# A change to a kernel

A Trainium2 kernel in raw Bass. Each change is traced through the code before it is run; then its result is given, and at the end why.

## The inputs

From the reference program:

~~~python
D_MODEL = 1024
BATCH = 1
SEQ = 512
DEPTH = 2
HEAD_DIM = 64
FOURIER_WIDTH = D_MODEL // 4
FOURIER_CH = HEAD_DIM
N_FOURIER_GROUPS = FOURIER_WIDTH // FOURIER_CH
ATTN_WIDTH = D_MODEL // 2
N_Q_HEADS = ATTN_WIDTH // HEAD_DIM
N_KV_HEADS = 2
KV_WIDTH = N_KV_HEADS * HEAD_DIM
MEM_WIDTH = D_MODEL // 4
N_MEM_HEADS = MEM_WIDTH // HEAD_DIM
N_MEM = 256
MIX_WIDTH = FOURIER_WIDTH + ATTN_WIDTH + MEM_WIDTH
IN_WIDTH = FOURIER_WIDTH + ATTN_WIDTH + 2 * KV_WIDTH + MEM_WIDTH
WINDOW = 128
BLOCK = 128
ROPE_THETA = 10000.0
D_FF = -(-8 * D_MODEL // (3 * 256)) * 256
EPS = 1e-6
NEG_INF = -1e30
D_FF_2 = 2816
NORM_EPS = 1e-6
LRU_WIDTH = 512
LRU_HEADS = 8
LRU_HEAD_DIM = LRU_WIDTH // LRU_HEADS
LRU_CONV_WIDTH = 4
LRU_C = 8.0
MLA_HEADS = 8
QK_NOPE_DIM = 64
QK_ROPE_DIM = 32
V_HEAD_DIM = 64
Q_LORA_RANK = 384
KV_LORA_RANK = 256
Q_BLOCK = 128
CONV_CH = 512
CONV_WIDTH = 31
N_BRANCH = 3
IN_A = 2 * LRU_WIDTH
IN_B = Q_LORA_RANK + KV_LORA_RANK + QK_ROPE_DIM
def setup_inputs(seed=0):
    out = dict(first_inputs(seed))
    for name, value in second_inputs(seed + 1).items():
        if name != "x":
            out[name + "_2"] = value
    return out
def setup_inputs(seed=0):
    import zlib
    import numpy as np
    out = dict(_drawn_inputs(seed))
    spreads = {}
    factors = {'sink': 8.0,
     'ffn1_norm_2': 8.0,
     'mix_norm_2': 4.463,
     'lru_conv_b_2': 2.886,
     'lru_b_gate_2': 25.369,
     'q_norm_2': 8.0,
     'kv_norm_2': 8.0,
     'conv_dw_b_2': 20.977,
     'conv_ln_g_2': 64.0,
     'conv_ln_b_2': 64.0,
     'conv_b_out_2': 47.665,
     'ffn2_norm_2': 8.0,
     'final_norm_2': 21.48,
     'b_in_2': 2.826}
    for name, (base, spread) in spreads.items():
        noise = np.random.default_rng([zlib.crc32(name.encode()), seed]).standard_normal(out[name].shape)
        drawn = base * np.exp(spread * noise) if base else spread * noise
        out[name] = __import__('jax').numpy.asarray(drawn.astype(out[name].dtype))
    for name, factor in factors.items():
        out[name] = (out[name] * factor).astype(out[name].dtype)
    return out
~~~

## The kernel

This version passes the check below. Parts that the changes do not touch are left out, as marked.

~~~python
from contextlib import ExitStack
import numpy as np
import concourse.bass as bass
from concourse import mybir
F32 = mybir.dt.float32
F32R = mybir.dt.float32r
I32 = mybir.dt.int32
ALU = mybir.AluOpType
ACT = mybir.ActivationFunctionType
P = 128
DEPTH = 2
SEQ = 512
D = 1024
DC = D // P
TC = SEQ // P
MEM = 256
FF = 2816
FC = FF // P
HEAD = 64
# ... lines 20 to 23 left out
LC = LRU // P
# ... lines 25 to 27 left out
QK = 96
PE_DIM = 32
CONV_TAPS = 31
LRU_TAPS = 4
IN_B = 1024
IN_C = IN_B + Q_RANK + KV_RANK + PE_DIM
# ... lines 34 to 52 left out
    at, columns = 0, {}
# ... lines 54 to 58 left out
    at = -(-at // P) * P
    columns["dw_w"] = (at, P)
    return columns, at // P + DEPTH
def rope_frequencies():
    half1 = HEAD // 2
# ... lines 64 to 70 stand in the diff
    m = np.zeros((n, n), np.float32)
    for r in range(n):
        base, j = r - r % (2 * half), r % (2 * half)
        if j < half:
            m[base + j + half, r] = -1.0
        else:
            m[base + j - half, r] = 1.0
    return m
CONSTS = {}
def constants():
    parts = []
    def add(name, a):
        wide = np.zeros((P, a.shape[1]), np.float32)
        wide[:a.shape[0]] = a
        CONSTS[name] = (sum(p.shape[1] for p in parts), a.shape[1])
        parts.append(wide)
    i = np.arange(P)
    add("ident", np.eye(P, dtype=np.float32))
    causal = np.where(i[None, :] <= i[:, None], 0.0, MASKED)
    add("causal", np.concatenate([np.zeros((P, 3 * P)), causal], axis=1))
    add("rot_pe", rotate_half(P, PE_DIM // 2))
# ... lines 92 to 104 stand in the diff
        add(name, np.kron(np.eye(2), m).astype(np.float32))
    return np.ascontiguousarray(np.concatenate(parts, axis=1).astype(np.float32))
def sequence_dft():
    n = np.arange(SEQ // 2)
    k = np.concatenate([np.arange(0, SEQ, 2), np.arange(1, SEQ, 2)])
    ang = 2 * np.pi * ((n[:, None] * k[None, :]) % SEQ) / SEQ
    return np.ascontiguousarray(
        (np.stack([np.cos(ang), np.sin(ang)], axis=1) / np.sqrt(SEQ)).astype(np.float32))
class Tally:
# ... lines 114 to 119 left out
    def apart(self, eng):
        if self.turn is not None:
            eng.sem_inc(self.carrier, 1)
    def one(self, name, by=1):
        self.n[name] = self.n.get(name, 0) + by
        return by
    def now(self, name):
        value = self.n.get(name, 0)
        if self.turn is not None and self.per_turn.get(name, 0):
            value = self.turn * self.per_turn[name] + value
        return value
    def next(self, name, by=1):
        self.one(name, by)
        return self.now(name)
    def turns(self, eng, first, end, per_turn, label):
        start = dict(self.n)
        eng.sem_inc(self.carrier, 1)
# ... lines 137 to 175 left out
def two_blocks(nc, t, out):
# ... lines 177 to 185 left out
    KB = 1024
    ident = place("ident", [P, P])
    ones = place("ones", [P, P])
# ... lines 189 to 200 left out
    rs = place("rs", [P, SEQ])
    BROADCASTS = top[0]
    rs_b = place("rs_b", [P, SEQ])
    final_gain = place("final_gain", [P, D], at=top[0])
    cosT = place("cosT", [P, SEQ])
    sinT = place("sinT", [P, SEQ])
    X = place("X", [P, 4, SEQ])
# ... lines 208 to 224 left out
    REGION_B = top[0]
# ... lines 226 to 259 left out
        at = {"S1": 2 * slot, "S4": 2 * slot + 1, "A22": 4}[name]
# ... lines 261 to 265 left out
        at = ("S1", "S4").index(name)
# ... lines 267 to 284 left out
    def in_b(name, shape, dt=F32):
        at = b1[0]
        b1[0] += 4 * int(np.prod(shape[1:]))
        assert b1[0] <= top[0]
        return place(name, shape, dt, at=at)
    mem_tok = place("mem_tok", [P, MEM // P, D], at=REGION_B)
    memT = place("memT", [P, DC, MEM], at=REGION_B + 8 * KB)
    y_mix = in_b("y_mix", [P, DC, SEQ])
    zfT = in_b("zfT", [P, 2, SEQ])
    qT = in_b("qT", [P, 4, SEQ])
    zkv = in_b("zkv", [P, 2, SEQ])
    kT = in_b("kT", [P, 2, SEQ])
    v_tok = in_b("v_tok", [P, TC, P])
    zmT = in_b("zmT", [P, 2, SEQ])
    kmT = in_b("kmT", [P, 2, MEM])
    vmT = in_b("vmT", [P, 2, MEM])
    vm_tok = in_b("vm_tok", [P, 2, 2 * P])
# ... lines 302 to 308 stand in the diff
    prob = in_b("prob", [P, 2, 4, 3 * P])
    third_prob = in_b("third_prob", [P, 4, 2 * P])
    b1[0] = REGION_B
    yc_hi = in_b("yc_hi", [P, LC, SEQ], F32R)
    yc_lo = in_b("yc_lo", [P, LC, SEQ], F32R)
    ya_hi = in_b("ya_hi", [P, LC, SEQ], F32R)
    ya_lo = in_b("ya_lo", [P, LC, SEQ], F32R)
    yb_hi = in_b("yb_hi", [P, LC, SEQ], F32R)
    yb_lo = in_b("yb_lo", [P, LC, SEQ], F32R)
    REGION_T = b1[0]
    gelu = in_b("gelu", [P, LC, SEQ])
    xa = in_b("xa", [P, LC, SEQ])
    sig = in_b("sig", [P, LC, 2, SEQ])
    lru_in = in_b("lru_in", [P, LC, SEQ])
# ... lines 323 to 369 left out
    with stack:
        G = [stack.enter_context(nc.psum_tensor(f"products{i}", [P, 2, SEQ], F32)) for i in range(2)]
        B4, B5, B6, B7 = (stack.enter_context(nc.psum_tensor(f"small{i}", [P, SEQ], F32)) for i in range(4))
        sems = {}
        def sem(name):
            sems[name] = stack.enter_context(nc.semaphore(name))
            return sems[name]
# ... lines 377 to 380 left out
        read_out = [sem("read_out0"), sem("read_out1")]
# ... lines 382 to 389 left out
        sin_done = sem("sin_done")
        x_ready = sem("x_ready")
        src_ready = sem("src_ready")
        ah_ready, al_ready = sem("ah_ready"), sem("al_ready")
        sq_ready, sq_used = sem("sq_ready"), sem("sq_used")
        totals_ready = sem("totals_ready")
        sum_ready = sem("sum_ready")
        pow_asked, pow_done = sem("pow_asked"), sem("pow_done")
        diag_ready, spread_read = sem("diag_ready"), sem("spread_read")
# ... lines 399 to 407 left out
        c11_ready, c21_ready, c22_ready = sem("c11_ready"), sem("c21_ready"), sem("c22_ready")
        tok_done, stat_ready, y_scaled, z_ready = (sem(n) for n in ("tok_done", "stat_ready", "y_scaled", "z_ready"))
# ... lines 410 to 415 stand in the diff
        row_read, chunks_read = sem("row_read"), sem("chunks_read")
        s_ready, m_ready, e_ready, p_ready = (sem(n) for n in ("s_ready", "m_ready", "e_ready", "p_ready"))
# ... lines 418 to 436 left out
        def col(name, l, c, last=P):
            first, step = columns[name]
            return params[0:last, l * step + first + c:l * step + first + c + 1]
# ... lines 440 to 443 left out
        window = window_quads(qT, kT, v_tok)
# ... lines 445 to 498 left out
        def wide(ap, n):
            return ap.unsqueeze(1).broadcast_to([ap.shape[0], n, ap.shape[-1]])
        @block.sync
        def _(sp):
# ... lines 503 to 507 left out
            def rows_of_parameters():
                sp.wait_ge(rows_zeroed, 1)
                for dst, src in other_rows:
                    sp.dma_start(dst, src).then_inc(other_rows_loaded, 16)
# ... lines 512 to 523 left out
            def head_unit(w, l, first, heads, width, nk):
# ... lines 525 to 527 left out
                src = t[w][l].rearrange("(k p) (h e) -> p k h e", p=P, e=width)
                at = 0
                for part in (slice(0, HEAD), slice(HEAD, width)):
                    n = heads * (part.stop - part.start)
                    for k in range(nk):
                        sp.dma_start(raw[:, s, at + k * n:at + (k + 1) * n].rearrange("p (h e) -> p h e", h=heads),
                                     src[:, k, first:first + heads, part]).then_inc(raw_loaded[s], 16)
# ... lines 535 to 604 left out
        def _(pe):
# ... lines 606 to 623 left out
            def piece(blocks, first=True, last=True, n=SEQ, fresh=False, hooks=None, signals=True, into=0, ends=False,
                      pairs=None, tell=None):
                s = (c.unit - 1) % 2
                pair = c.group % 2
                if first:
                    pe.wait_ge(read_out[pair], c.next(f"read_out{pair}"))
                order = [(b, k) for b, (_, terms) in enumerate(blocks) for k in range(len(terms))]
                if fresh or tell or pairs is not None:
                    order.sort(key=lambda at: at[1])
                for b, k in order:
                    m, terms = blocks[b]
                    at, hi, lo = terms[k]
                    if (b, k) in (hooks or {}):
                        hooks[b, k]()
                    if fresh:
                        if b == 0:
                            fresh_chunk(G[pair], blocks, k, s, n)
                        continue
                    if pairs is not None and b == 0 and k % 2 == 0:
                        pe.wait_ge(hl_ready, pairs + k // 2 + 1)
                    for q, (w, x) in enumerate(((w_hi, hi), (w_hi, lo), (w_lo, hi))):
                        mm = pe.matmul(G[pair][0:m, into + b, 0:n], w[:, s, at:at + m], x,
                                       start=(first or into > 0) and k == 0 and q == 0,
                                       stop=(last or ends) and k == len(terms) - 1 and q == 2)
                    if tell and (b, k) == (len(blocks) - 1, tell):
                        mm.then_inc(chunks_read, 1)
                if fresh:
                    mm = c.last
                if signals:
                    mm.then_inc(piece_done, 1)
                if last:
                    c.group += 1
# ... lines 656 to 661 left out
            def by_tokens(hi, lo, halves, before, last_stage=False):
                p = c.group % 2
                scaled = c.now("y_scaled")
# ... lines 665 to 689 left out
                banks = turned_banks(p)
# ... lines 691 to 723 left out
            def spread(n=SEQ):
                pe.wait_ge(diag_ready, c.next("diag_ready"))
                pe.matmul(B7[:, 0:n], ones[:], X[:, 1, 0:n], start=True, stop=True).then_inc(sum_ready, 1)
# ... lines 727 to 899 left out
            def all_read_out():
                for p in range(2):
                    pe.wait_ge(read_out[p], c.now(f"read_out{p}") + 1)
# ... lines 903 to 915 left out
            def first_unit():
# ... lines 917 to 919 left out
                pe.wait_ge(read_out[pair], c.next(f"read_out{pair}"))
                pe.wait_ge(hi_ready, 1)
                for k in range(DC):
                    pe.wait_ge(ah_ready, c.next("ah_ready"))
# ... lines 924 to 926 left out
                for k in range(DC):
                    pe.wait_ge(al_ready, c.next("al_ready"))
# ... lines 929 to 947 left out
            for l in range(DEPTH):
# ... lines 949 to 965 left out
                    beside[0, 4] = other_parameters
                full(hooks=beside)
# ... lines 968 to 984 stand in the diff
                    mm.then_inc(swap_ready, 1)
# ... lines 986 to 992 stand in the diff
                        for i, name in enumerate(("dft_cos", "dft_sin")):
# ... lines 994 to 1013 stand in the diff
                        if b == 0:
                            take_unit()
# ... lines 1016 to 1025 left out
                def fourier_tile(tc):
                    if tc:
                        pe.wait_ge(four_copied, c.next("four_copied"))
# ... lines 1029 to 1032 left out
                def fourier_rows(j, part):
                    if part == 0:
                        pe.wait_ge(four_copied, c.next("four_copied"))
# ... lines 1036 to 1047 left out
                def fill(i, part):
                    if i < 4:
                        fill_tile(a_hi, a_lo, i % 2, part)
                    elif i < 6:
                        if i == 4 and part == 0:
                            pe.wait_ge(al_ready, c.next("al_ready", DC))
# ... lines 1054 to 1060 left out
                    elif i == 6:
                        pe.wait_ge(swap_copied, c.next("swap_copied"))
                        pe.wait_ge(four_copied, c.next("four_copied"))
# ... lines 1064 to 1070 left out
                    elif i == len(quads) - 1 and part == 0:
                        pe.wait_ge(four_copied, c.next("four_copied"))
                        sum_groups(mix_totals[:1], columns=fill_bank)
                    elif i == len(quads) and part == 0:
                        spread_groups(mix_totals[:1], (B4[:],))
                        sum_groups(mix_totals[1:2])
                def score(i):
# ... lines 1078 to 1087 stand in the diff
                        if r >= 2:
                            mm.then_inc(s_ready, 1)
                n_turned = 0
# ... lines 1091 to 1096 stand in the diff
                        def turn(j):
                            tiles = prob_rows(i - 1)
                            for r in range(4):
                                mm = pe.transpose(turn_bank(n_turned + j)[:, r * P:(r + 1) * P], tiles[:, r, j * P:(j + 1) * P], ident[:])
                            mm.then_inc(t_ready, 1)
                        def product(j):
# ... lines 1103 to 1105 left out
                            for half in range(2):
                                mm = pe.matmul(out_bank[half * HEAD:(half + 1) * HEAD, 0:2 * P], qd["vs"][j][half],
# ... lines 1108 to 1130 left out
                def before(u, n, t, k):
# ... lines 1132 to 1139 left out
                    pe.wait_ge(al_ready, c.next("al_ready"))
# ... lines 1141 to 1143 left out
            for l in range(DEPTH):
# ... lines 1145 to 1180 left out
                pe.wait_ge(al_ready, c.next("al_ready", 2))
                def heads_piece(blocks, copied=False):
                    pair = c.group % 2
                    free = c.next(f"read_out{pair}")
                    if not copied:
                        pe.wait_ge(read_out[pair], free)
# ... lines 1187 to 1202 left out
                keys, values = slice(0, HEAD), slice(HEAD, P)
# ... lines 1204 to 1209 left out
                pe.matmul(B5[0:QK, :], rot_pe[0:QK, 0:QK], craw[0:QK, 5, :], start=True, stop=True).then_inc(rot_ready, 1)
                pe.wait_ge(al_ready, c.next("al_ready", 3))
                def rotated(u, beside):
                    pe.wait_ge(pe_copied, c.next("pe_copied"))
                    pe.matmul((B4[:], G[beside][:, 1, :])[u], rot_pe[:], X[:, u, :], start=True, stop=True).then_inc(rot_ready, 1)
# ... lines 1215 to 1284 left out
        def _(act):
# ... lines 1286 to 1305 left out
            def group_skipped():
                c.one(f"read_out{out_name()}")
            def square(src, n=SEQ, at_register=False):
                act.wait_ge(sq_used, c.now("sq_used"))
                if at_register:
                    c.apart(act)
                act.activation(X[:, 0, 0:n], src, ACT.Square).then_inc(sq_ready, 1)
                c.one("sq_used")
# ... lines 1314 to 1586 left out
            for dst, src in first_rows:
                act.dma_start(dst, src).then_inc(rows_loaded, 16)
            def sine(table, slot, tile=X):
                act.wait_ge(angle, c.next("angle"))
                act.activation(table[:], tile[:, slot, :], ACT.Sin).then_inc(sin_done, c.one("sin_done"))
            for i in range(FIRST_CHUNKS):
                act.wait_ge(turned, i + 1)
                act.activation(xT[:, i, :], (B4, B5, B6, B7)[i][:], ACT.Copy).then_inc(xt_first, 1)
# ... lines 1595 to 1597 left out
            for i in range(DC):
# ... lines 1599 to 1604 left out
                act.activation(a_hi[:, i, :], xT[:, i, :], ACT.Copy, scale=col("g_pre_mix", 0, i)).then_inc(ah_ready, 1)
            c.one("x_ready", DC)
            for l in range(DEPTH):
                if l == 0:
# ... lines 1609 to 1611 left out
                    act.activation(params[:, n_first:P], B5[:, n_first:P], ACT.Copy)
                    act.activation(params[:, P:n_param_tiles * P], B4[:, 0:(n_param_tiles - 1) * P], ACT.Copy).then_inc(turn_copied, 1)
# ... lines 1614 to 1616 left out
                if l == 0:
                    sine(sinT, 3, angles)
                    sine(cosT, 0, angles)
                group_skipped()
                for i in range(DC // 2):
                    act.wait_ge(swap_ready, c.next("swap_ready"))
                    act.activation(memT[:, 2 * i:2 * i + 2, :], B6[:], ACT.Copy).then_inc(swap_copied, 1)
# ... lines 1624 to 1631 stand in the diff
                act.activation(v_tok[:], B6[:], ACT.Copy).then_inc(swap_copied, 1)
                act.wait_ge(four_ready, c.next("four_ready"))
# ... lines 1634 to 1641 stand in the diff
                    if c.fouriers >= TC:
                        dst = y_mix[:, c.fouriers - TC, :].rearrange("p (n two) -> p two n", two=2)
                        src = fill_bank.rearrange("p (two n) -> p two n", two=2)
                    act.activation(dst, src, ACT.Copy).then_inc(four_copied, 1)
# ... lines 1646 to 1661 left out
                for i in range(len(quads) + 1):
# ... lines 1663 to 1676 left out
                    if i == 9:
                        act.wait_ge(o_used, c.next("o_used", last_window))
                        for chunk in GROUPS[0]:
                            act.activation(mix_squares[chunk], y_mix[:, chunk, :], ACT.Square).then_inc(sq_ready, 1)
                    if i in (6, 7, 9, 10):
                        fourier_copy()
                    if i == 11:
                        act.wait_ge(four_copied, c.next("four_copied", 3 + TC))
                        for chunk in GROUPS[1]:
                            act.activation(mix_squares[chunk], y_mix[:, chunk, :], ACT.Square).then_inc(sq_ready, 1)
# ... lines 1687 to 1692 left out
                for n, i in enumerate(mix_order):
                    if n == 2:
                        act.wait_ge(o_used, c.next("o_used", len(quads) - last_window))
                        for chunk in GROUPS[2]:
                            act.activation(mix_squares[chunk], y_mix[:, chunk, :], ACT.Square).then_inc(sq_ready, 1)
                    act.wait_ge(src_ready, c.next("src_ready"))
                    act.activation(a_hi[:, i, :], X[:, 2 + n % 2, :], ACT.Copy).then_inc(ah_ready, 1)
# ... lines 1700 to 1710 left out
            for l in range(DEPTH):
                ffn("ffn1_norm", l, False, between=(positions, lambda: sine(sinT, 3), lambda: sine(cosT, 0), softplus), next_gain=("mix_norm", l), early=l > 0)
                def conv_gate(j):
                    group_read()
                    c.apart(act)
                    act.activation(X[:, 3, :], X[:, 3, :], ACT.Sigmoid, bias=col("b_c", l, LC + j)).then_inc(bias_done, 1)
# ... lines 1717 to 1719 left out
                for j in range(4):
# ... lines 1721 to 1723 left out
                    for b in range(2):
                        i = 2 * j + b
                        dst = lru_in[:, i, :] if j < 2 else gelu[:, i - LC, :]
                        act.activation(dst, X[:, 2 + b, :], ACT.Identity if j < 2 else ACT.Gelu_apprx_tanh,
                                       bias=col("b_a", l, i)).then_inc(bias_done, 1)
                for i in range(LC):
                    for j, name in enumerate(("b_r", "b_i")):
                        act.wait_ge(gates_ready, c.next("gates_ready"))
                        c.apart(act)
                        act.activation(sig[:, i, j, :], (B4, B5, B6, B7)[i % 2 * 2 + j][:], ACT.Sigmoid,
                                       bias=col(name, l, i)).then_inc(sig_ready, 1)
# ... lines 1735 to 1743 left out
                def high_of_lru(i):
                    act.wait_ge(v_ready, c.next("v_ready"))
                    act.activation(ya_hi[:, i, :], gelu[:, i, :], ACT.Copy).then_inc(ah_ready, 1)
# ... lines 1747 to 1877 left out
        def _(dve):
            c = Tally("vector")
            def settled():
                dve.wait_ge(dve_step, c.now("dve_step"))
            def stepped(ins):
                ins.then_inc(dve_step, c.one("dve_step"))
# ... lines 1884 to 1889 left out
            def piece():
                dve.wait_ge(piece_done, c.next("piece_done"))
            def group():
                p = c.group % 2
                c.group += 1
                return p
# ... lines 1896 to 1898 left out
            def taken(ins, p):
                ins.then_inc(read_out[p], c.one(f"read_out{p}"))
            def scaled(dst, p, r, n=SEQ, blocks=2):
                taken(dve.tensor_tensor(dst, G[p][:, 0:blocks, 0:n], wide(r[:, 0:n], blocks), ALU.mult), p)
# ... lines 1903 to 1905 left out
            def add_square(n=SEQ, tile=0):
                dve.wait_ge(sq_ready, c.next("sq_ready"))
                dve.tensor_tensor(X[:, 1, 0:n], X[:, 1, 0:n], X[:, tile, 0:n], ALU.add).then_inc(sq_used, c.one("sq_used"))
# ... lines 1909 to 1951 left out
            def group_totals(groups, squares, signals=True):
                chunks = sum(groups, ())
# ... lines 1954 to 1981 left out
            def by_tokens(halves, gain, l, next_gain):
# ... lines 1983 to 2003 left out
                banks = turned_banks(p)
# ... lines 2005 to 2014 left out
            def last_tokens(scale):
                first, second = token_banks(c.group % 2)
                def add(i, half):
                    dst = out_tok[:, i, half * SEQ:(half + 1) * SEQ]
                    dve.scalar_tensor_tensor(dst, (first, second)[half][i], scale, dst, ALU.mult, ALU.add).then_inc(
                        x_added, c.one("x_added"))
# ... lines 2021 to 2347 left out
            def rope_reduced(parts, tile=X, first=True):
                src = tile[:, 1, :] if first else tile[:, 3, :]
                for part in parts:
                    stepped(dve.scalar_tensor_tensor(tile[:, 3, :], tile[:, 2, :], -part, src, ALU.mult, ALU.add))
                    settled()
                    src = tile[:, 3, :]
            def rope_angle_of_sine(tile=X):
                dve.tensor_scalar(tile[:, 3, :], tile[:, 3, :], 3.1415925, -3.1415925, ALU.min, ALU.max).then_inc(angle, c.one("angle"))
            def rope_angle_of_cosine(tile=X):
# ... lines 2357 to 2359 left out
                dve.tensor_scalar(tile[:, 0, :], tile[:, 2, :], float(np.pi / 2), None, ALU.add).then_inc(angle, c.one("angle"))
# ... lines 2361 to 2395 left out
            def second_table():
                rope_angle_of_cosine()
                dve.wait_ge(sin_done, c.next("sin_done", 2))
            dve.wait_ge(pool_step, 2)
            dve.memset(rows[:], 0.0).then_inc(rows_zeroed, 1)
            dve.memset(ones[:], 1.0).then_inc(sq_used, c.one("sq_used"))
            dve.memset(tiny[:, 0, :], 0.0).then_inc(read_out[0], c.one("read_out0"))
            dve.memset(tiny[:, 4, :], 0.0).then_inc(read_out[1], c.one("read_out1"))
# ... lines 2404 to 2406 left out
            for i in range(FIRST_CHUNKS, DC):
                dve.wait_ge(turned, i + 2)
                dve.tensor_copy(xT[:, i, :], (B4, B5, B6, B7)[i % 4][:]).then_inc(xt_copied, 1)
# ... lines 2410 to 2412 left out
            for l in range(DEPTH):
# ... lines 2414 to 2424 left out
                    rope_angle_of_sine(angles)
                    rope_angle_of_cosine(angles)
# ... lines 2427 to 2487 stand in the diff
                           kmT[:, 0, :], kmT[:, 1, :], vmT[:, 0, :], vmT[:, 1, :])[n]
                    width, scales = (SEQ, rs) if n < 4 else (MEM, rs_b)
                    dve.tensor_tensor(dst, fill_bank[:, 0:width], scales[:, 0:width], ALU.mult).then_inc(
                        fill_read, c.one("fill_read"))
                    if n < 2:
# ... lines 2493 to 2495 left out
                        stepped(dve.tensor_tensor(folded[:, n, SEQ // 2:SEQ], early, late_half, ALU.subtract))
# ... lines 2497 to 2502 left out
                def maxima_of(i):
# ... lines 2504 to 2519 left out
                    else:
                        below = minus_sinks[:, bass.ds(l * WINDOW_HEADS + qd["sink"], 4)]
                        stepped(dve.scalar_tensor_tensor(stats[:, 3, four], stats[:, 0, four], -HEAD ** -0.5, below,
                                                         ALU.mult, ALU.min))
                        settled()
                        negated = dve.tensor_tensor(stats[:, 2, four], stats[:, 3, four], below, ALU.subtract)
                    negated.then_inc(m_ready, 1)
                for i in range(len(quads) + 1):
# ... lines 2528 to 2532 left out
                        if i >= 2:
                            out_evict(i - 2)
# ... lines 2535 to 2541 stand in the diff
                        fill_evict(n_fill)
                    if i == 12:
# ... lines 2544 to 2556 left out
                            scaled_row = dve.tensor_scalar(tile, tile, stats[:, 2, s:s + 1], None, ALU.mult)
                        scaled_row.then_inc(p_ready, c.one("p_ready"))
                    if i == 10:
# ... lines 2560 to 2565 stand in the diff
                        group_roots(GROUPS[:1], mix_squares, columns=fill_bank)
                c.one("t_ready", sum(qd["n"] // P for qd in quads[-3:]))
                dve.wait_ge(t_ready, c.now("t_ready"))
                dve.wait_ge(p_ready, c.now("p_ready"))
                def normal(n, bank):
                    i = mix_order[n]
                    if n >= 2:
                        dve.wait_ge(al_ready, c.now("al_ready"))
                    dve.scalar_tensor_tensor(X[:, 2 + n % 2, :], y_mix[:, i, :], col("g_grp", l, i), bank[:],
                                             ALU.mult, ALU.mult).then_inc(src_ready, c.one("src_ready"))
                def low(n):
                    i = mix_order[n]
                    low_of(a_lo[:, i, :], X[:, 2 + n % 2, :], a_hi[:, i, :], "al_ready")
                    c.one("al_ready")
                dve.wait_ge(al_ready, c.now("al_ready"))
                dve.wait_ge(sum_ready, c.next("sum_ready"))
# ... lines 2582 to 2594 left out
                dve.wait_ge(sum_ready, c.next("sum_ready"))
# ... lines 2596 to 2602 left out
                dve.wait_ge(sum_ready, c.next("sum_ready"))
# ... lines 2604 to 2610 left out
            for l in range(DEPTH):
# ... lines 2612 to 2617 left out
                def conv_taps(count):
                    for _ in range(min(count, len(todo))):
                        i, k = todo.pop(0)
                        w = params[:, bass.ds(l * per31 + (at31 + k * LC + i), 1)]
                        late = CONV_TAPS - 1 - k
# ... lines 2623 to 2633 left out
                def short_conv(i):
                    at, per = columns["conv4_w"]
                    for k in reversed(range(LRU_TAPS)):
                        w = params[:, bass.ds(l * per + (at + k * LC + i), 1)]
                        late = LRU_TAPS - 1 - k
# ... lines 2639 to 2750 left out
                dve.tensor_tensor(X[turn, 2, :], B5[turn, :], sinT[turn, :], ALU.mult).then_inc(rot_used, c.one("rot_used"))
# ... lines 2752 to 2760 left out
                    dve.tensor_tensor(X[:, 2 - 2 * u, :], product, sinT[:], ALU.mult).then_inc(rot_used, c.one("rot_used"))
# ... lines 2762 to 2803 left out
                def last_queries():
                    turned_queries(1, range(1, 4))
                    dve.wait_ge(rope_ready, c.now("rope_ready"))
# ... lines 2807 to 2818 left out
                for j in range(DC // 2):
# ... lines 2820 to 2828 left out
                    for b in range(2):
# ... lines 2830 to 2835 left out
                        dve.wait_ge(read_out[p], c.now(f"read_out{p}"))
# ... lines 2837 to 2844 left out
                for j in range(0, DC // 2, 2):
                    for half in range(2):
# ... lines 2847 to 2850 left out
                        if j == 0 and half == 0:
                            dve.wait_ge(sum_ready, c.next("sum_ready"))
# ... lines 2853 to 2858 left out
                    for half in range(2):
# ... lines 2860 to 2864 left out
                        for b in range(2):
                            done = dve.scalar_tensor_tensor(gates[:, b, :], G[p][:, b, :], col("conv_b_out", l, two.start + b),
# ... lines 2867 to 2870 left out
                        dve.wait_ge(read_out[p], c.now(f"read_out{p}"))
# ... lines 2872 to 2878 left out
                for j in range(4):
# ... lines 2880 to 2884 left out
                    dve.wait_ge(read_out[p], c.now(f"read_out{p}"))
# ... lines 2886 to 2889 left out
        def _(pool):
# ... lines 2891 to 2914 left out
            for dst, src in gain_rows:
                pool.dma_start(dst, src).then_inc(gain_rows_loaded, 16)
            for l in range(DEPTH):
# ... lines 2918 to 2921 left out
                for name, tile in c1.items():
# ... lines 2923 to 2925 left out
                pool.wait_ge(wf_zeroed, c.next("wf_zeroed"))
                c.apart(pool)
# ... lines 2928 to 2934 stand in the diff
                c.one("fill_done", 4)
                c.one("x_ready", DC)
# ... lines 2937 to 2942 left out
            for l in range(DEPTH):
# ... lines 2944 to 2959 left out
                pool.dma_start(kv_head[HEAD:QK, :, :],
                               craw[HEAD:QK, 5, :].unsqueeze(1).broadcast_to([PE_DIM, MLA_HEADS, SEQ])).then_inc(keys_landed, 16)
# ... lines 2962 to 2966 left out
def row_copies(t, rows, columns):
# ... lines 2968 to 2975 left out
    for name, n in counts.items():
        first, step = columns[name]
        if name != "dw_w":
            dst = rows[first % P:first % P + DEPTH * n, first // P, :]
# ... lines 2980 to 2988 left out
        for l in range(DEPTH):
            at = first + l * step
            dst = rows[at % P:at % P + n, at // P, :]
            if name in biases:
                src = t["b_in_2"][l, biases[name]:biases[name] + n * P].rearrange("(c p) -> c p", p=P)
            elif name == "b_kpe":
                dst = dst[:, 0:QK]
                src = t["b_in_2"][l:l + 1, IN_C - QK:IN_C]
            elif name in ("b_r", "b_i"):
                half = HEAD * (name == "b_i")
                dst = dst.rearrange("c (t e) -> c t e", t=2)
                src = t["lru_b_gate_2"][l, :, half:half + HEAD].rearrange("(c t) e -> c t e", t=2)
            else:
                assert name == "dw_w"
                src = t["conv_dw_w_2"][l].rearrange("k (c p) -> (k c) p", p=P)
# ... lines 3004 to 3026 left out
~~~

## The check

Each version is built for the chip and then run in the instruction-level simulator with its race detector on. The run must end, and the outputs must be finite and agree with the reference within bounds. A version can fail by a data race, a semaphore race, a deadlock, NaN or inf, wrong values, a read of memory that it has not written, or a refusal by the build. The simulator fills memory that was never written with NaN and refuses most reads of bytes that still belong to an earlier tile. The race detector takes semaphore waits and drains, with what follows from them, as order. Queue order serves between TensorE's matmuls and transposes, except in the row-tile case below; on another engine it does not order a compute instruction's write after an earlier compute instruction's read, whatever the distance. It also counts as data races, when nothing orders them, two engines on one PSUM bank and 32-partition quadrant, reads included; two matmuls from different row tiles of one tiling mode into one bank and quadrant; and two Pool instructions in which different Q7 cores both read or both write the same 16 partitions, the cores being counted from each operand's start partition. A wait on an engine's compute instruction covers its earlier compute instructions. Most reads of SBUF or PSUM bytes last written under another tensor's name are refused, padding included.

## Change 1, to the kernel above

~~~diff
--- before.py
+++ after.py
@@ -64,7 +64,7 @@
     f1 = np.exp(np.float32(-np.log(10000.0)) * np.arange(half1, dtype=np.float32) * np.float32(2.0 / HEAD))
     f2 = np.float32(10000.0) ** (-np.arange(0, PE_DIM, 2, dtype=np.float32) / np.float32(PE_DIM))
     out = np.zeros((P, 2), np.float32)
-    out[:, 0] = np.tile(f1.astype(np.float32), P // half1)
+    out[:, 0] = np.tile(np.concatenate([-f1, f1]).astype(np.float32), P // HEAD)
     out[:, 1] = np.tile(f2.astype(np.float32), 2 * P // PE_DIM)
     return out
 def rotate_half(n, half):
@@ -92,13 +92,6 @@
     add("freq", rope_frequencies())
     before = np.where(i[None, :] >= i[:, None], 0.0, MASKED)
     add("window", np.concatenate([before, np.zeros((P, P)), causal], axis=1))
-    rot = rotate_half(P, HEAD // 2)
-    add("rot_q", rot)
-    for j in range(2):
-        dup = np.zeros((P, P), np.float32)
-        dup[HEAD * j + i % HEAD, i] = 1.0
-        add(f"dup{j}", dup)
-        add(f"rot_k{j}", dup @ rot)
     n = np.arange(HEAD)
     ang = 2 * np.pi * ((n[:, None] * n[None, :]) % HEAD) / HEAD
     for name, m in (("dft_cos", np.cos(ang) / 8.0), ("dft_sin", -np.sin(ang) / 8.0)):
@@ -302,7 +295,8 @@
     wf = in_b("wf", [P, 2, P])
     mf = in_b("mf", [P, 2, 2, P])
     c1 = {name: in_b("c_" + name, [P, CONSTS[name][1]])
-          for name in ("window", "rot_q", "dup0", "rot_k0", "dup1", "rot_k1", "dft_cos", "dft_sin")}
+          for name in ("window", "dft_cos", "dft_sin")}
+    k_swap = in_b("k_swap", [P, SEQ])
     m_hi = in_b("m_hi", [P, DC, MEM], F32R)
     m_lo = in_b("m_lo", [P, DC, MEM], F32R)
     angles = place("angles", [P, 4, SEQ], at=b1[0])
@@ -410,6 +404,9 @@
         mem_loaded, c1_loaded, wf_zeroed, wf_loaded, dft_loaded = (
             sem(n) for n in ("mem_loaded", "c1_loaded", "wf_zeroed", "wf_loaded", "dft_loaded"))
         rot_ready, rot_used, rope_ready = sem("rot_ready"), sem("rot_used"), sem("rope_ready")
+        k_scaled, q_scaled, k_roped = sem("k_scaled"), sem("q_scaled"), sem("k_roped")
+        k_swapped, q_swapped = sem("k_swapped"), sem("q_swapped")
+        k_landed = [sem(f"k_landed{j}") for j in range(2)]
         swap_ready, swap_copied = sem("swap_ready"), sem("swap_copied")
         even_read, pe_copied = sem("even_read"), sem("pe_copied")
         four_ready, four_copied = sem("four_ready"), sem("four_copied")
@@ -968,17 +965,11 @@
                 c.one("swap_copied")
                 def evicted(pair):
                     pe.wait_ge(read_out[pair], c.now(f"read_out{pair}") + 1)
-                def keys(j):
-                    for bank, name in ((B4, f"dup{j}"), (B5, f"rot_k{j}")):
-                        if j:
-                            pe.wait_ge(rot_used, c.next("rot_used"))
-                        pe.matmul(bank[:], c1[name][:], zkv[:, 0, :], start=True, stop=True).then_inc(rot_ready, 1)
                 first_pair = c.group % 2
                 def first_keys():
                     pe.wait_ge(c1_loaded, c.next("c1_loaded", 16 * len(c1)))
                     pe.wait_ge(turn_copied, 2)
                     pe.wait_ge(read_out[first_pair], c.now(f"read_out{first_pair}"))
-                    keys(0)
                     pe.wait_ge(swap_copied, c.now("swap_copied"))
                     for j in range(TC):
                         mm = pe.transpose(B6[:, j * P:(j + 1) * P], zkv[:, 1, j * P:(j + 1) * P], ident[:])
@@ -986,7 +977,6 @@
                 def during_queries():
                     c.one("sq_used", DC)
                     sum_channels(MEM)
-                    keys(1)
                     pe.wait_ge(swap_copied, c.next("swap_copied"))
                     pe.wait_ge(wf_loaded, c.next("wf_loaded", 32))
                     for j in range(2):
@@ -994,20 +984,12 @@
                             at = (2 * j + i) * P
                             mm = pe.matmul(B6[:, at:at + P], c1[name][:], wf[:, j, :], start=True, stop=True)
                     mm.then_inc(four_ready, 1)
-                    rotated_queries(0)
                 spare = 1 - c.group % 2
-                def rotated_queries(first):
-                    pe.wait_ge(read_out[spare], c.next(f"read_out{spare}"))
-                    for i in range(2):
-                        pe.matmul(G[spare][:, i, :], c1["rot_q"][:], qT[:, first + i, :],
-                                  start=True, stop=True).then_inc(rot_ready, 1)
                 full(hooks={(0, 3): first_keys, (1, 3): during_queries})
-                spread(MEM)
-                evicted(1 - spare)
-                rotated_queries(2)
+                pe.wait_ge(diag_ready, c.next("diag_ready"))
+                pe.wait_ge(read_out[spare], c.now(f"read_out{spare}") + 1)
+                pe.matmul(G[spare][:, 0, 0:MEM], ones[:], X[:, 1, 0:MEM], start=True, stop=True).then_inc(sum_ready, 1)
                 pe.wait_ge(four_copied, c.now("four_copied") + 1)
-                pe.wait_ge(spread_read, c.next("spread_read"))
-                pe.wait_ge(rot_used, c.next("rot_used", 2))
                 c.group += 1
                 def fill_tile(hi, lo, b, part, parts=2, n=SEQ):
                     if part == 0:
@@ -1078,10 +1060,9 @@
                     qd = quads[i]
                     if i:
                         pe.wait_ge(m_ready, c.next("m_ready"))
-                    if i == 0:
-                        pe.wait_ge(rope_ready, c.next("rope_ready", 4))
-                    if i == TC:
-                        pe.wait_ge(rope_ready, c.next("rope_ready", 2))
+                    if i in (0, TC):
+                        pe.wait_ge(rope_ready, c.next("rope_ready"))
+                        pe.wait_ge(k_landed[i // TC], c.next(f"k_landed{i // TC}", 32))
                     for r in (0, 2, 1, 3):
                         q, k = qd["rows"][r]
                         mm = pe.matmul(score_banks[r][:, 0:qd["n"]], q, k, start=True, stop=True)
@@ -1091,6 +1072,10 @@
                 for i in range(len(quads) + 1):
                     if i <= ahead_from:
                         score(i)
+                    if i == 0:
+                        evicted(1 - spare)
+                    if i == 1:
+                        pe.wait_ge(spread_read, c.next("spread_read"))
                     if i:
                         qd = quads[i - 1]
                         blocks = qd["n"] // P
@@ -1624,8 +1609,11 @@
                 act.wait_ge(swap_copied, c.next("swap_copied", DC // 2))
                 c.apart(act)
                 for i in range(DC):
+                    act.wait_ge(sq_used, c.now("sq_used") - min(i, 1))
+                    act.activation(X[:, 0, i % 2 * MEM:(i % 2 + 1) * MEM], memT[:, i, :], ACT.Square).then_inc(sq_ready, 1)
+                    c.one("sq_used")
+                for i in range(DC):
                     act.activation(m_hi[:, i, :], memT[:, i, :], ACT.Copy, scale=col("g_mem", l, i)).then_inc(ah_ready, 1)
-                    square(memT[:, i, :], MEM)
                 unit_done()
                 group_skipped()
                 act.wait_ge(swap_ready, c.next("swap_ready"))
@@ -1634,8 +1622,7 @@
                 act.activation(mf[:], B6[:], ACT.Copy).then_inc(four_copied, 1)
                 unit_done()
                 group_skipped()
-                c.one(f"read_out{c.group % 2}")
-                group_skipped()
+                c.group += 1
                 def fourier_copy():
                     act.wait_ge(four_ready, c.next("four_ready"))
                     dst, src = ab[:, c.fouriers % TC, :], fill_bank
@@ -2427,61 +2414,60 @@
                 piece()
                 split_lo()
                 inverse_rms(rs, D)
-                scaled(zkv[:], group(), rs)
+                def scaled_for_rope(dst, signal):
+                    p = group()
+                    scaled(dst, p, rs)
+                    dve.wait_ge(read_out[p], c.now(f"read_out{p}"))
+                    dve.sem_inc(signal, 1)
+                scaled_for_rope(zkv[:], k_scaled)
+                piece()
+                scaled_for_rope(qT[:, 0:2, :], q_scaled)
                 begin_sum()
                 for i in range(DC):
-                    dve.wait_ge(ah_ready, c.next("ah_ready"))
-                    dve.scalar_tensor_tensor(m_lo[:, i, :], memT[:, i, :], col("g_mem", l, i), m_hi[:, i, :].bitcast(F32),
-                                             ALU.mult, ALU.subtract).then_inc(al_ready, c.one("al_ready"))
-                    add_square(MEM)
-                if l == 0:
-                    dve.wait_ge(sin_done, c.next("sin_done", 2))
-                piece()
-                scaled(qT[:, 0:2, :], group(), rs)
-                def keys(j):
-                    dve.wait_ge(rope_ready, c.now("rope_ready"))
-                    dve.wait_ge(rot_ready, c.next("rot_ready", 2))
-                    dve.tensor_tensor(kT[:, j, :], B4[:], cosT[:], ALU.mult).then_inc(rot_used, c.one("rot_used"))
-                    dve.tensor_tensor(X[:, 2, :], B5[:], sinT[:], ALU.mult).then_inc(rot_used, c.one("rot_used"))
-                    dve.wait_ge(rot_used, c.now("rot_used"))
-                    dve.tensor_tensor(kT[:, j, :], kT[:, j, :], X[:, 2, :], ALU.add).then_inc(rope_ready, c.one("rope_ready"))
-                def queries(banks, first, done, between=None):
-                    dve.wait_ge(rope_ready, c.now("rope_ready"))
-                    dve.wait_ge(rot_ready, c.next("rot_ready", 2))
-                    for i in range(2):
-                        used = dve.tensor_tensor(X[:, 2 + i, :], banks[i], sinT[:], ALU.mult)
-                        if i:
-                            taken(used, done)
-                        else:
-                            stepped(used)
-                    for i in range(2):
-                        stepped(dve.tensor_tensor(qT[:, first + i, :], qT[:, first + i, :], cosT[:], ALU.mult))
-                    dve.wait_ge(read_out[done], c.now(f"read_out{done}"))
+                    dve.wait_ge(sq_used, c.now("sq_used"))
+                    dve.wait_ge(sq_ready, c.next("sq_ready"))
+                    dve.tensor_tensor(X[:, 1, 0:MEM], X[:, 1, 0:MEM], X[:, 0, i % 2 * MEM:(i % 2 + 1) * MEM],
+                                      ALU.add).then_inc(sq_used, c.one("sq_used"))
+                def memory_lows(chunks):
+                    for i in chunks:
+                        dve.wait_ge(ah_ready, c.next("ah_ready"))
+                        dve.scalar_tensor_tensor(m_lo[:, i, :], memT[:, i, :], col("g_mem", l, i),
+                                                 m_hi[:, i, :].bitcast(F32), ALU.mult, ALU.subtract).then_inc(
+                                                     al_ready, c.one("al_ready"))
+                def keys():
+                    if l == 0:
+                        dve.wait_ge(sin_done, c.next("sin_done", 2))
+                    dve.wait_ge(k_swapped, c.next("k_swapped", 16 * 4))
+                    stepped(dve.tensor_tensor(k_swap[:], k_swap[:], sinT[:], ALU.mult))
+                    stepped(dve.tensor_tensor(zkv[:, 0, :], zkv[:, 0, :], cosT[:], ALU.mult))
                     settled()
-                    for i in range(2):
-                        if i and between:
-                            between()
-                        dve.tensor_tensor(qT[:, first + i, :], qT[:, first + i, :], X[:, 2 + i, :],
-                                          ALU.add).then_inc(rope_ready, c.one("rope_ready"))
-                keys(0)
+                    dve.tensor_tensor(zkv[:, 0, :], zkv[:, 0, :], k_swap[:], ALU.add).then_inc(k_roped, 1)
+                def queries(first):
+                    q2, swapped = qT[:, first:first + 2, :], X[:, 2:4, :]
+                    dve.wait_ge(q_swapped, c.next("q_swapped", 16 * 4))
+                    stepped(dve.tensor_tensor(swapped, swapped, wide(sinT[:], 2), ALU.mult))
+                    stepped(dve.tensor_tensor(q2, q2, wide(cosT[:], 2), ALU.mult))
+                    settled()
+                    dve.tensor_tensor(q2, q2, swapped, ALU.add).then_inc(rope_ready, c.one("rope_ready"))
+                keys()
+                queries(0)
                 dve.wait_ge(sum_ready, c.next("sum_ready"))
                 dve.tensor_scalar(mean_sq[:, 0:MEM // P], B7[:, 0:MEM // P], 1.0 / D, EPS, ALU.mult, ALU.add).then_inc(pow_asked, 1)
                 split_lo()
-                keys(1)
                 dve.wait_ge(pow_done, c.next("pow_done"))
                 for i in range(MEM // P):
                     last = dve.tensor_scalar(X[:, 1, i * P:(i + 1) * P], ident[:], mean_sq[:, i:i + 1], None, ALU.mult)
                 last.then_inc(diag_ready, 1)
-                late = 1 - c.group % 2
-                def other_queries():
-                    piece()
-                    scaled(qT[:, 2:4, :], group(), rs)
-                queries((G[late][:, 0, :], G[late][:, 1, :]), 0, late, between=other_queries)
-                dve.wait_ge(sum_ready, c.next("sum_ready"))
-                dve.tensor_copy(rs_b[:, 0:MEM], B7[:, 0:MEM]).then_inc(spread_read, 1)
-                dve.wait_ge(spread_read, c.next("spread_read"))
+                dve.wait_ge(rope_ready, c.now("rope_ready"))
+                spare = 1 - c.group % 2
+                piece()
+                scaled_for_rope(qT[:, 2:4, :], q_scaled)
                 split_lo()
                 c.group += 1
+                def memory_roots():
+                    dve.wait_ge(sum_ready, c.next("sum_ready"))
+                    dve.tensor_copy(rs_b[:, 0:MEM], G[spare][:, 0, 0:MEM]).then_inc(spread_read, 1)
+                    dve.wait_ge(spread_read, c.next("spread_read"))
                 def fill_evict(n):
                     dve.wait_ge(fill_done, c.next("fill_done"))
                     dst = (zfT[:, 0, :], zfT[:, 1, :], zmT[:, 0, :], zmT[:, 1, :],
@@ -2535,7 +2521,9 @@
                     if score_with(i) is not None:
                         maxima_of(score_with(i))
                     if i == 0:
-                        queries((G[late][:, 0, :], G[late][:, 1, :]), 2, late)
+                        memory_roots()
+                    if i == 1:
+                        queries(2)
                     if i >= len(quads):
                         out_evict(i - 2)
                     for n_fill in {4: (4,), 5: (6,)}.get(i, ()):
@@ -2560,6 +2548,8 @@
                         group_totals(GROUPS[:1], mix_squares)
                     if i == ahead_from:
                         maxima_of(i + 1)
+                    if i in (0, 3):
+                        memory_lows(range(4) if i == 0 else range(4, DC))
                     if i in (2, 4, 5):
                         split_lo()
                     if i == 11:
@@ -2928,7 +2918,22 @@
                 for half in range(2):
                     pool.dma_start(wf[half * HEAD:(half + 1) * HEAD, :, half * HEAD:(half + 1) * HEAD],
                                    t["w_fourier"][bass.ds(l, 1), half::2].rearrange("o j c e -> c (o j) e")).then_inc(wf_loaded, 16)
+                def swapped_halves(dst, src, landed):
+                    for at in range(0, P, HEAD // 2):
+                        other = at ^ (HEAD // 2)
+                        pool.dma_start(dst[at:at + HEAD // 2], src[other:other + HEAD // 2]).then_inc(landed, 16)
+                pool.wait_ge(k_scaled, c.next("k_scaled"))
+                swapped_halves(k_swap[:], zkv[:, 0, :], k_swapped)
+                pool.wait_ge(q_scaled, c.next("q_scaled"))
+                swapped_halves(X[:, 2:4, :], qT[:, 0:2, :], q_swapped)
+                pool.wait_ge(k_roped, c.next("k_roped"))
+                for j in range(2):
+                    for half in range(2):
+                        pool.dma_start(kT[half * HEAD:(half + 1) * HEAD, j, :],
+                                       zkv[j * HEAD:(j + 1) * HEAD, 0, :]).then_inc(k_landed[j], 16)
                 inverse_roots(MEM // P)
+                pool.wait_ge(q_scaled, c.next("q_scaled"))
+                swapped_halves(X[:, 2:4, :], qT[:, 2:4, :], q_swapped)
                 pool.wait_ge(fill_done, c.next("fill_done", 4))
                 c.apart(pool)
                 pool.dma_start(dft[:], t["dft"].rearrange("(t p) i n -> p t i n", p=P)).then_inc(dft_loaded, 16)
~~~

### Trace

1. Hunks in order.
- `rope_frequencies`: column 0 becomes -f1, f1 per 64 rows.
- `constants`: drops rot_q, dup0/1, rot_k0/1.
- Layout: `c1` keeps three tiles; `k_swap` [P, 512] is added.
- Semaphores: k_scaled, q_scaled, k_roped, k_swapped, q_swapped, k_landed[2].
- PE: `keys` and `rotated_queries` go; the memory spread moves from B7 to `G[spare][:, 0]`.
- PE scores: one rope_ready plus k_landed at i = 0 and i = TC.
- PE loop: eviction wait at i = 0, spread_read wait at i = 1.
- ACT: squares first, alternating halves of X[:, 0]; then m_hi; one read_out count fewer in each of two places.
- DVE: new keys and queries; m_lo moves into the quad loop; memory_roots at i = 0, queries(2) at i = 1.
- Pool: three batches of four swap DMAs and four kT copies.

2. Sign. The old matrix has `m[base + j + half, r] = -1.0` for j < 32, so row r gets -x[r+32], and the other half gets +x[r-32]. New: the swap gives x[r^32] and sin(-f·pos) is negative on rows 0..31 of each 64. The products match. Cosine is even. Do negative angles survive the reduction? `rope_reduced` subtracts multiples, and `ALU.min, ALU.max` clamps on both sides; the rounding and the cosine fold are left out. The printed lines show nothing one-sided, and column 1 is unchanged.

3. Space. Five [P, 128] tiles go, 2560 bytes; `k_swap` takes 2048. Everything behind moves down 512 bytes, so the region shrinks. `c1_loaded` uses `16 * len(c1)`, which follows the three names.

4. Swap DMAs. at = 0, 32, 64, 96 reads other = 32, 0, 96, 64. Four DMAs of 16 make 64, matching `16 * 4`. Partitions come from dim 0 alone, shapes are [32, 512] and [32, 2, 512], and no cast occurs. Source readiness: `scaled` increments read_out, DVE waits for that count, then `dve.sem_inc(signal, 1)`. The Trainium skill's PSUM page warns that a sequencer increment is not a completion signal by itself; here the preceding wait on the instruction's own increment supplies the completion.

5. Keys. DVE waits for k_swapped before changing `k_swap` or zkv[:, 0], so the DMAs have finished reading and writing. Both products are stepped and `settled()` precedes the add, which increments k_roped. Pool waits, then copies zkv rows 64j..64j+63 into both halves of kT[:, j]. The removed dup matrix has `dup[HEAD * j + i % HEAD, i] = 1.0`: the same layout. Each k_landed[j] gets 32 per layer, exactly the PE wait, at i = 0 for j = 0 and i = 4 for j = 1. A partial completion cannot meet 32 in layer 0 or 64 in layer 1.

6. X[:, 2:4] is rewritten by the second query batch. Could it overtake queries(0)? DVE executes `dve.wait_ge(rope_ready, c.now("rope_ready"))` before the second q_scaled, and Pool waits for that. The final read of the first batch is therefore complete. In queries, q2 and X change only after q_swapped. `wide(sinT[:], 2)` is [P, 2, 512], the operand shape. rope_ready gets two increments per layer; PE consumes two.

7. Squares. With base B, ACT waits B at i = 0, B at i = 1, B+1 at i = 2, B+6 at i = 7. B+i-1 means adds 0..i-2 are complete, so half i%2 is free. DVE waits sq_used up to its last add and sq_ready for the square, which orders both the accumulation and its source. memT is 256 wide, and 2·256 fills the 512 slot.

8. read_out counts. Call the kv pair a; q01 uses 1-a and q23 uses a. Formerly 1-a had three releases per layer here (q01, two query steps); now one. PE loses two `c.next`, DVE two `taken`, ACT one `c.one` and one `group_skipped` count while keeping its `c.group += 1`. All drop by two. PE's spread waits `c.now(...) + 1`, the q01 eviction, without consuming it; the next user of that pair consumes it.

9. PSUM. With keys gone, B4 and B5 have no reader here, so the missing rot_used waits guard nothing. B7's sum is read by DVE before diag_ready, for which PE waits. B6 is covered by four_copied. `G[spare][:, 0]` is written after q01's eviction and read under sum_ready; PE waits spread_read at i = 1. Could score(0), or a fill at i = 0, touch a G bank too early? The lists `score_banks`, `turn_bank` and `fill_bank` are left out. The placement fits scores in B4..B7 and a fill in `G[1 - spare]`, but the page does not show it.

10. m_lo is delayed to i = 0 (chunks 0..3) and i = 3 (4..7), and reads memT. If b1 begins at REGION_B (unprinted), y_mix covers mem_tok and memT, with memT starting at 8 KiB, where y_mix chunk 4 begins. DVE evicts quads 0 and 1 at i = 2, 3. Quads 0..3 use the first key head; Fourier occupies chunks 0 and 1 by `y_mix[:, c.fouriers - TC, :]`, so these evictions would be chunks 2 and 3, bytes 4 to 8 KiB, outside memT. The second key head's chunks 4, 5 come from i = 6. Is the DVE write after the DVE read ordered? The lows increment al_ready, PE's fill 4 waits `c.next("al_ready", DC)`, and later PE products feed those evictions: a chain through PE. The quad-to-chunk map itself is left out.

11. Deadlock. PE's fill 4 needs lows from DVE's i = 3, which need ACT's m_hi and, ahead of them on DVE, that trip's waits on PE and ACT work that comes before fill 4. ACT's squares now wait for adds behind the q01 piece; ACT has already made the memT copies by then, and the kv split precedes the adds. PE's q23 hook needs these sums while DVE's keys and queries(0) need only Pool and, in layer 0, sin_done. Pool reaches inverse_roots after k_roped, which DVE signals before pow_asked; its second q_scaled wait follows pow_done. At i = 0 DVE makes memory_roots, which PE awaits only after score(1). No cycle appears.

12. Memory roots: rs_b is first used by fills 4 and later, after i = 0, and the copy waits on itself. G[spare] there equals PE's spare: DVE computes `1 - c.group % 2` before q23's group, giving 1-a, as on PE.

13. No fault follows from the printed lines. The riskiest access is m_lo's late read of memT beside y_mix, closed by the al_ready wait at fill 4 and the chunk addresses; next is the moved spread in G[spare], closed by spread_read at i = 1. Hidden bank lists leave some doubt. The forecast is a pass.

Verdict before the run: it passes the check (chance of passing: 76 in 100).

### Result

The version passed the check. It also gave the right result on a Trainium2 chip.

## Why change 1 passed

A near version failed with a data race:

~~~text
PsumBankConflict: PSUM bank conflict (core 0): PE WRITE(small2) and the earlier Activation READ(small2) both use PSUM bank 6, partitions 0-31, and nothing orders them: the earlier instruction is Activation instruction #55 and engine PE is only synchronized with Activation instructions through #54.
Prior Instruction I-21676 : ACT Activation wait:S[four_ready]>=1 out=[dt.float32@mf_110_set:[[512, 128], [1, 512]]] in=[dt.float32@small2_set:[[512, 128], [1, 512]], 0, 1, 0] func=ActivationFunctionType.Copy  update:S[four_copied]++1
[cut]
~~~

From that version to this one:

~~~diff
--- before.py
+++ after.py
@@ -990,4 +990,5 @@
                 pe.wait_ge(read_out[spare], c.now(f"read_out{spare}") + 1)
                 pe.matmul(G[spare][:, 0, 0:MEM], ones[:], X[:, 1, 0:MEM], start=True, stop=True).then_inc(sum_ready, 1)
+                pe.wait_ge(four_copied, c.now("four_copied") + 1)
                 c.group += 1
                 def fill_tile(hi, lo, b, part, parts=2, n=SEQ):
@@ -1075,5 +1076,4 @@
                         evicted(1 - spare)
                     if i == 1:
-                        pe.wait_ge(four_copied, c.now("four_copied") + 1)
                         pe.wait_ge(spread_read, c.next("spread_read"))
                     if i:
~~~

The near version broke at bank B6, the message's `small2`. PE fills B6 with the `dft_cos`/`dft_sin` products and signals `four_ready`; ACT then runs `act.activation(mf[:], B6[:], ACT.Copy).then_inc(four_copied, 1)`. Change 1 moved PE's `spread_read` wait from this point into the score loop and removed the `rot_used` wait here, but kept `pe.wait_ge(four_copied, c.now("four_copied") + 1)` before `c.group += 1`, so no score matmul can be issued before that copy ends.

The near version had this wait under `if i == 1:` instead. In that loop `score(i)` comes first, so `score(0)` and `score(1)` were already issued. The message names the unordered pair: a PE write of `small2` against Activation instruction #55, which waits `S[four_ready]>=1`, writes `mf` and increments `four_copied`; PE knew Activation only through #54. The write is likely a score matmul: `score_banks` is left out, and the message does not name PE's instruction.

The deciding rule is in the message and the check: two engines on one PSUM bank and quadrant need an order, reads included. The Trainium skill's PSUM page agrees and describes the collision as a hardware error. The passing kernel has the same wait in the same place. The near version on a chip: not run.

The trace in hindsight. The forecast was right. Step 9 decided it, with "B6 is covered by four_copied", though it did not quote the line or show that it stands ahead of `score(0)`; the last step ranked m_lo's late read and the moved spread as riskier. Recounted: 2560 bytes out and 2048 in, 64 per swap batch, 32 per `k_landed`, and sq_used waits of B, B, B+1 up to B+6 all hold. Step 2's hidden rounding, step 9's placement of scores in B4..B7 and step 10's start of b1 and quad-to-chunk map rested on left-out lines or a guess. The pass shows that the hidden bank lists and the memT overlap raise no fault in the simulator, though not what they hold; the chip run settles that the swapped-sine rotation gives right values there.

To carry over. When a change removes or moves PE waits around a PSUM bank that ScalarE evicts, check that the wait on that eviction still precedes the first matmul that may write the bank; inside a loop, compare its place with the call that issues the matmul, not just the trip number.
